# A change to a kernel

A Trainium2 kernel in raw Bass. Each change is traced through the code before it is run; then its result is given, and at the end why.

## The inputs

From the reference program:

~~~python
D_MODEL = 2048
BATCH = 1
SEQ = 256
DEPTH = 1
D_MIX = D_MODEL
HG_DK = 128
HG_DV = 128
HG_WIDTH = D_MIX // 2
HG_HEADS = HG_WIDTH // HG_DV
HG_QK = HG_HEADS * HG_DK
GDN_DK = 128
GDN_DV = 128
GDN_WIDTH = D_MIX - HG_WIDTH
GDN_HEADS = GDN_WIDTH // GDN_DV
GDN_QK = GDN_HEADS * GDN_DK
CONV_K = 4
CHUNK = 64
D_FF = 4 * D_MODEL
N_MOD = 6
EPS = 1e-6
HG_COLS = 2 * HG_QK + 2 * HG_WIDTH
GDN_CONV_CH = 2 * GDN_QK + GDN_WIDTH
GDN_COLS = GDN_CONV_CH + GDN_WIDTH + 2 * GDN_HEADS
IN_COLS = HG_COLS + GDN_COLS
MEM_LEN = 256
HEAD_DIM = 64
A_WIDTH = 3 * D_MODEL // 8
A_HEADS = A_WIDTH // HEAD_DIM
A_PATTERNS = ((128, 1), (512, 4), (2048, 16))
B_WIDTH = D_MODEL // 4
B_HEADS = B_WIDTH // HEAD_DIM
BLOCK_Q = 128
C_HEADS = 4
C_VW = 3 * D_MODEL // 8
C_DV = C_VW // C_HEADS
C_DK = C_DV // 2
C_KW = C_HEADS * C_DK
C_GATE_RANK = 16
C_GATE_TAU = 16.0
C_CHUNK = 64
MIX_WIDTH = A_WIDTH + B_WIDTH + C_VW
PROJ_WIDTH = sum(PROJ_SPLITS)
CROSS_HEADS = 4
CROSS_DH = 128
CONV_W = 3
def setup_inputs(seed=0):
    out = dict(first_inputs(seed))
    for name, value in second_inputs(seed + 1).items():
        if name != "x":
            out[name + "_2"] = value
    return out
def setup_inputs(seed=0):
    import zlib
    import numpy as np
    out = dict(_drawn_inputs(seed))
    spreads = {}
    factors = {'post_mix_norm': 2.737,
     'pre_ffn_norm': 2.821,
     'post_ffn_norm': 2.968,
     'hg_norm': 3.543,
     'gdn_norm': 4.416,
     'mem_norm_2': 7.797,
     'f_bias_2': 64.0,
     'c_gate_b_2': 4.271,
     'c_norm_2': 3.324,
     'norm_cross_2': 8.0,
     'conv_b_2': 36.177,
     'norm_ffn_2': 8.0}
    for name, (base, spread) in spreads.items():
        noise = np.random.default_rng([zlib.crc32(name.encode()), seed]).standard_normal(out[name].shape)
        drawn = base * np.exp(spread * noise) if base else spread * noise
        out[name] = __import__('jax').numpy.asarray(drawn.astype(out[name].dtype))
    for name, factor in factors.items():
        out[name] = (out[name] * factor).astype(out[name].dtype)
    return out
~~~

## The kernel

This version passes the check below. Parts that the changes do not touch are left out, as marked.

~~~python
import numpy as np
import concourse.bass as bass
from concourse import mybir
from contextlib import ExitStack
F32 = mybir.dt.float32
F32R = mybir.dt.float32r
U8 = mybir.dt.uint8
ALU = mybir.AluOpType
ACT = mybir.ActivationFunctionType
AX = mybir.AxisListType.X
ds = bass.ds
D, T = 2048, 256
KT = D // 128
TT = T // 128
CH = 128
H1, DH = 8, 128
GRP = H1 * DH
INC = 8 * GRP + 2 * H1
DFF = 4 * D
EPS = 1e-6
# ... lines 21 to 27 left out
UW = 1024
RAWN, SPN = 4, 4
# ... lines 30 to 32 left out
def mod_loads(half_row, pair, *positions):
    return {j: (half_row, pair + n) for n, j in enumerate(positions)}
# ... lines 35 to 38 left out
        self.ada, self.phase, self.mid = ada, phase, mid
# ... lines 40 to 46 left out
    u, n, done, signals = 0, len(first_loads), [1] * 4, [1] * 4
    rel = {m: ("first", x[1] + 1) if x[0] == "w" else ("mod", mod_sums[x]) for m, x in enumerate(first_loads)}
    prev = dict(end=dict(u=None, done=list(done), banks=4, width=UW, out=first_out, col=first_out[2]))
    ada = 0
# ... lines 51 to 84 left out
    tail.at = dict(u=u, n=n, ada=ada, done=list(done), signals=list(signals), prev=prev["end"])
# ... lines 86 to 102 left out
    count = (d <= 128).astype(int) + (d % 4 == 0) + (d % 16 == 0)
# ... lines 104 to 111 left out
def block_pair(nc, a, out, stop=None):
    with ExitStack() as ctx:
        sems = {}
        def S(name):
            if name not in sems:
                sems[name] = ctx.enter_context(nc.semaphore(name))
            return sems[name]
        def psb(name, shape, dt=F32):
# ... lines 120 to 126 left out
        MOD = psb("modulation", [128, 4, D])
        CF = psb("tables", [128, 6, 128])
# ... lines 129 to 132 left out
        SM = psb("small", [128, 256])
# ... lines 134 to 138 left out
        IDENT, ONES, UPPER, AFTER, NEG_T, CAUSAL = (CF[:, j, :] for j in range(6))
        LT = [("lhs_high", [128, KT, T], F32R), ("lhs_low", [128, KT, T], F32R)]
        LH, LL, P = region(*LT, ("proj", [128, TT, INC], F32))
# ... lines 142 to 146 left out
        LH2, LL2, X, Y, L2H, L2L, NAT, VEC = region(
            ("lhs2_high", [128, KT, T], F32R), ("lhs2_low", [128, KT, T], F32R),
            ("x2_rows", [128, TT, D], F32), ("y_rows", [128, TT, D], F32),
            ("hid_high", [128, 8, T], F32R), ("hid_low", [128, 8, T], F32R), ("hid_rows", [128, TT, UW], F32),
            ("vec", [128, D], F32))
# ... lines 152 to 157 left out
        PS = ctx.enter_context(nc.psum_tensor("banks", [128, 8, 512], F32))
        NARROW1 = 2 * H1
        GROUPS = [(0, 6), (6, 4), (10, 4), (14, 2)]
        FIRST_LOADS = []
        for q, (k0, nk) in enumerate(GROUPS):
# ... lines 163 to 181 left out
        first = (LH, LL)
        second = (LH2, LL2)
        hid = (L2H, L2L)
        def whole(name, out_kind, tensor, cols, lhs=second, kn=KT, hooks0=None):
            chunks = []
            for c0 in range(0, cols, UW):
                w = min(UW, cols - c0)
                chunks.append(ck(name, 0, c0, kn, w, lhs, (out_kind, tensor, c0, 0), phase=hooks0 if c0 == 0 else None))
            return chunks
        def in1(j, phase=None, ada=None, col0=0):
            return ck("w_in", 0, j * UW + col0, KT, UW - col0, first, ("copy", P, j * UW + col0, 0), phase=phase, ada=ada)
        def up1(c, step=0, phase=None, ada=None):
            return ck("w_ff1", 0, c * UW, KT, UW, second, ("relu", NAT, 0, 0), col_step=step * UW, phase=phase, ada=ada)
        def down1(c, step=0, phase=None, ada=(None, None)):
            return [ck("w_ff2", c * UW, h * UW, 8, UW, hid, ("add", Y, h * UW, 0), row_step=step * UW,
                       phase=phase if h == 0 else "none", ada=ada[h]) for h in range(2)]
# ... lines 198 to 203 left out
        def down2(c, step=0, phase=None):
            kn = min(8, (DFF2 - c * UW) // 128)
            return [ck("w_down_2", c * UW, h * UW, kn, UW, hid, ("add", X, h * UW, 0), row_step=step * UW,
                       phase=phase if h == 0 else "none") for h in range(2)]
# ... lines 208 to 210 left out
        for n, j in enumerate((6, 7, 0, 1, 2, 3)):
            for x in ((1, 2, 3, 5, 7), (1, 2, 3, 5, 6, 7))[n >= 4]:
                in_ada.setdefault(j, {})[x] = divmod(sum(len(y) for y in in_ada.values()), 8)
        segs = [(1, [in1(5, "conv0", None, 512), in1(6, "conv1", in_ada[6]), in1(7, "conv2", in_ada[7])] +
# ... lines 215 to 225 stand in the diff
            "kv": [(1, whole("w_ckv_2", "copy", KV, 2 * XH * XD, lhs=(LL2, MEML), hooks0="norm_mem"))],
            "cq": [(1, whole("w_cq_2", "copy", QX, XH * XD, hooks0="norm_cross"))],
            "co": [(1, whole("w_co_2", "add", X, D, kn=4, hooks0="cross"))],
            "ffn2": [(1, up2(0, phases=("norm_ffn2", None))), (1, up2(1, phases=("hid2", None))),
                     (4, down2(0, 1, "hid_wait") + up2(2, 1, ("hid2", None))),
                     ],
        }
# ... lines 233 to 238 stand in the diff
            SLOT_OF[id(c)] = slot_no
            slot_no += c.kn
        for n, c in enumerate(stages["mix2"][0][1]):
            c.tiles = OUT_TILES[n // 2]
        for name, part in stages.items():
# ... lines 244 to 251 left out
        RELEASE, TAIL = number(segs, FIRST_LOADS, DVE_SUMS, ("copy", P, 4 * UW, 0))
        round_of, r = {}, 0
# ... lines 254 to 258 left out
        def sp_chunk(sp, c, i):
            n = c.at["n"]
            def load(dst, src):
                nonlocal n
                if n >= RAWN:
                    kind, value = RELEASE[n - RAWN]
# ... lines 265 to 345 left out
        def out_banks(c, i, kinds):
            p = c.at["prev"]
            if p is None or p["out"][0] not in kinds:
                return
            q = c.step["prev"] if i is not None else p
            for b in range(p["banks"]):
                h, t = divmod(b, 2)
                count = val(p["done"][b], c.ddone[b], i)
                last = b == p["banks"] - 1 and p["u"] is not None
                unit = val(p["u"], c.du, i) if last else None
                yield (b, t, h, min(512, p["width"] - 512 * h), count, (S("unit_used"), unit) if last else
                       (S(f"bank_done{b}"), DONE_BUT_LAST(c, b, i)), val(p["col"], q["col"] - p["col"], i))
# ... lines 358 to 360 left out
        def act_evac(act, c, i):
            for b, t, h, w, count, (sem, value), col in out_banks(c, i, ("copy", "relu")):
                kind, dst = c.at["prev"]["out"][0:2]
                act.wait_ge(sem, value)
                lo = col + 512 * h
# ... lines 366 to 372 stand in the diff
                dve.tensor_tensor(o, o, PS[:, b, 0:w], ALU.add).then_inc(S(f"bank_free{b}"), 1)
            for b, t, h, w, count, _, _ in out_banks(c, i, ("relu",)):
                dve.wait_ge(S(f"bank_free{b}"), count)
                o = NAT[:, t, 512 * h:512 * h + w]
                dve.tensor_tensor(o, o, o, ALU.mult).then_inc(S("hid_squared"), 1)
        def pe_round(pe, r, rows, kt0, nk, i=None, step=0, f0=0):
            if r >= 4:
                pe.wait_ge(S("round_free"), val(r - 3, step, i))
            bank = PS[:, 4 + r % 4, :].rearrange("p (k t) -> p k t", k=2)
            for k in range(nk):
                for t in range(TT):
                    c0 = f0 + (kt0 + k) * 128
                    tr = nc.tensor.transpose(bank[:, k, 128 * t:128 * t + 128], rows[:, t, c0:c0 + 128], IDENT)
            tr.then_inc(S("round_ready"), 1)
        def act_round(act, r, lh, kt0, nk, i=None, step=0):
            act.wait_ge(S("round_ready"), val(r + 1, step, i))
            act.activation(lh[:, kt0:kt0 + nk, :].rearrange("p k t -> p (k t)"), PS[:, 4 + r % 4, 0:nk * T],
                           ACT.Copy).then_inc(S("round_high"), 1)
        HIGHS = {}
        def dve_round(dve, r, lh, ll, kt0, nk, nhigh, i=None, step=0, hstep=0):
            dve.wait_ge(S("round_high"), val(nhigh, hstep, i))
            dve.tensor_tensor(ll[:, kt0:kt0 + nk, :].rearrange("p k t -> p (k t)"), PS[:, 4 + r % 4, 0:nk * T],
# ... lines 395 to 416 stand in the diff
                self.eng = eng
            def __call__(self, ins):
                Chain.n += 1
                ins.then_inc(S("vector_step"), 1)
# ... lines 421 to 447 stand in the diff
        def row_vector(name, cols=D):
            return a[name].rearrange("(o n) -> o n", o=1).to_broadcast([128, cols])
        COND = COLS[:, 112:128]
# ... lines 451 to 664 left out
            def run(self, unit):
                while self.at is not None and self.at <= unit:
                    step = next(self.program, "end")
                    assert step is None or step == "end" or step > self.at
                    self.at = None if step == "end" else self.at + 1 if step is None else step
# ... lines 670 to 680 left out
            def wait(self, eng, name, count):
                eng.wait_ge(S(f"decay_{name}"), count + (0 if self.first else self.TOTAL[name]))
# ... lines 683 to 809 left out
        def cols(x, c0, n=GRP):
# ... lines 811 to 820 left out
        def bank_cols(b0, nb):
            return PS[:, b0:b0 + nb, :].rearrange("p b n -> p (b n)")
# ... lines 823 to 860 left out
        def pe_mix1(pe):
# ... lines 862 to 943 left out
            def heads(o, a_, b_, start=True, stop=True):
# ... lines 945 to 949 left out
            heads(0, XT[:, 0, :], RHS[:, 0, :]).then_inc(S("z_ready"), 1)
            pe.wait_ge(S("z_copied"), 1)
            heads(1, K21, Z[:, 0, :]).then_inc(S("c21_ready"), 1)
            pe.wait_ge(S("rhs_made"), 3)
            heads(0, XT[:, 1, :], RHS[:, 1, :]).then_inc(S("z_ready"), 1)
            heads(1, QKG[:, 0, :], Z[:, 0, :]).then_inc(S("gdn_out"), 1)
            pe.wait_ge(S("z_copied"), 2)
            for h in range(H1):
                hs = slice(128 * h, 128 * h + 128)
# ... lines 959 to 965 stand in the diff
                act.activation(MOD[:, comp, :], bank_cols(4 * comp, 4), ACT.Copy).then_inc(S("mod_copied"), 1)
            act.wait_ge(S("hg_turned"), 1)
            act.activation(LB[:, 2, :], bank_cols(4, 4), ACT.Sigmoid).then_inc(S("hg_gated"), 1)
# ... lines 969 to 1033 left out
        ADA_IN = 4 * KT
# ... lines 1035 to 1181 left out
        def with_narrow1(n, fns):
# ... lines 1183 to 1197 left out
            else:
                pe[0] = lambda pe: pe_narrow_turn(pe, 0, NARROW1)
                pe[3] = lambda pe: pe.wait_ge(S("narrow_taken"), 1)
                dve[0] = lambda dve: dve_narrow_take(dve, 0, P[:, :, 8 * GRP:8 * GRP + NARROW1], NARROW1, 0)
            return dict(pe=pe, act=act, dve=dve)
# ... lines 1203 to 1214 stand in the diff
        def dve_norm_rows(dve, link, name, dst, src, w, shift=None):
            for t in range(TT):
                dve_rstd(dve, name, t)
                for c0, c1 in ((0, D),) if t < TT - 1 else ((0, D // 2), (D // 2, D)):
                    last = dve.scalar_tensor_tensor(out=dst[:, t, c0:c1], in0=src[:, t, c0:c1], scalar=rstd(name, t),
                                                    in1=w[:, c0:c1], op0=ALU.mult, op1=ALU.mult)
                    if shift is not None:
                        link(last)
                        last = dve.tensor_tensor(dst[:, t, c0:c1], dst[:, t, c0:c1], shift[:, c0:c1], ALU.add)
                    if t == TT - 1:
                        last.then_inc(S("h_ready"), 1)
        def pool_norm_ffn1(pool):
# ... lines 1227 to 1229 left out
            pool.wait_ge(S("round_ready"), round_of["mix1"] + 8)
            pool.dma_start(X[:, :, :], a["x"].rearrange("(t p) d -> p t d", p=128)).then_inc(S("x2_in"), 16)
            pool.dma_start(VEC[:, :], row_vector("post_mix_norm")).then_inc(S("vecs_in"), 16)
# ... lines 1233 to 1267 stand in the diff
                    base, step = HID[id(c)], 4 if i is not None else 0
                    if j == 0:
                        pe.wait_ge(S("hid_squared"), val(4 * base + 4, 4 if i is not None else 0, i))
                    pe_round(pe, round_of["hid1"] + 4 * base + j, NAT, 2 * j, 2, i, step)
                return f
            def act_j(j):
                def f(act, c, i):
                    act_round(act, round_of["hid1"] + 4 * HID[id(c)] + j, L2H, 2 * j, 2, i, 4 if i is not None else 0)
                return f
            def dve_j(j):
                def f(dve, c, i):
                    r = 4 * HID[id(c)] + j
                    st = 4 if i is not None else 0
                    dve_round(dve, round_of["hid1"] + r, L2H, L2L, 2 * j, 2, nhigh_of["hid1"] + r + 1, i, st, st)
                return f
            return dict(pe=[pe_j(j) for j in range(4)], act=[act_j(j) for j in range(4)], dve=[dve_j(j) for j in range(4)])
        HID, AT = {}, {}
# ... lines 1285 to 1311 left out
        def dve_y_whole(dve, name):
            for b in range(4):
                dve.wait_ge(S(f"bank_free{b}"), AT[name]["done"][b])
        def pool_norm_in2(pool):
            pool.wait_ge(S("h_ready"), 2)
            pool.dma_start(VEC[:, :], row_vector("post_ffn_norm")).then_inc(S("vecs_in"), 16)
            pool.wait_ge(S("round_ready"), round_of["hid1_last"] + 4)
            pool.dma_start(VEC2, row_vector("norm_mix_2")).then_inc(S("vecs_in"), 16)
            pool_rstd(pool, "post_ffn")
            pool_rstd(pool, "mix_in")
            pool.wait_ge(S("rstd_ready"), MEANS_BEFORE["mix_in"] + TT)
# ... lines 1323 to 1345 stand in the diff
        FL = 3 * NA + 3 * BH * HD
# ... lines 1347 to 1350 left out
        LBF = LB[:, :, :].rearrange("p j n -> p (j n)")
# ... lines 1352 to 1358 left out
        MAXES, SUMS = SM[:, 32:48], SM[:, 48:64]
        BPS = (4, 6, 7, 5)
        MEMR = LBF[:, 0:4096].rearrange("p (t d) -> p t d", t=TT)
# ... lines 1362 to 1401 left out
        def pe_mix2(pe):
# ... lines 1403 to 1431 left out
            def value(h):
# ... lines 1433 to 1442 left out
            def attention(first_head, heads):
                for n in range(heads + 4):
                    if n < heads:
                        score(first_head + n)
                    if 2 <= n < heads + 2:
                        turn(first_head + n - 2)
# ... lines 1449 to 1463 stand in the diff
                                 start=True, stop=True).then_inc(S("distances_ready"), 1)
# ... lines 1465 to 1555 left out
        def act_mix2(act):
# ... lines 1557 to 1565 left out
            def expo(h):
                act.wait_ge(S("maxed"), h + 1)
                for t, (c0, c1) in enumerate(((0, 128), (128, 384))):
                    m = 2 * (h % 8) + t
                    last = act.activation(ER[:, h % 3, c0:c1], ER[:, h % 3, c0:c1], ACT.Exp, bias=MAXES[:, m:m + 1],
                                          accum_out=SUMS[:, m:m + 1])
# ... lines 1572 to 1577 left out
            def attention(first_head, heads):
                for n in range(heads + 2):
                    if n >= 2:
                        ptcopy(first_head + n - 2)
                    if n < heads:
# ... lines 1583 to 1593 stand in the diff
            qk_copy(0)
            yield 20
# ... lines 1596 to 1644 left out
            for b in range(4):
                act.wait_ge(S(f"bank_free{b}"), AT["w_out_ab"]["done"][b])
            for t in range(TT):
                act.activation(P2[:, t, RC:RC + 768], P2[:, t, RC:RC + 768], ACT.Silu).then_inc(S("gla_gate"), 1)
# ... lines 1649 to 1658 stand in the diff
        def log_sigmoid_args(dve, link, x, neg, ab):
            link(dve.tensor_scalar(neg, x, -1.0, None, ALU.mult))
            link(dve.tensor_tensor(ab, x, neg, ALU.max))
        def dve_mix2(dve):
# ... lines 1663 to 1694 left out
            def attention(first_head, heads):
                for n in range(heads + 4):
                    if n >= 4:
                        output(first_head + n - 4)
                    if n < heads:
# ... lines 1700 to 1706 stand in the diff
            yield from attention(0, AH)
# ... lines 1708 to 1798 left out
        def pool_norm_mem(pool):
            pool_rstd(pool, "mem")
            pool.wait_ge(S("unit_used"), AT["norm_mem"]["u"])
            pool.dma_start(VEC2, row_vector("norm_cross_2")).then_inc(S("vecs_in"), 16)
            pool_rstd(pool, "cross_in")
        def act_norm_mem(act):
            act_split(act, "norm_mem", LL2)
# ... lines 1806 to 1812 stand in the diff
            dve_y_whole(dve, "norm_mem")
            dve_rows_ready(dve)
            dve.wait_ge(S("vecs_in"), 80)
            dve_norm_rows(dve, link, "cross_in", Y, X, VEC2)
# ... lines 1817 to 1823 stand in the diff
        XQT = YF[:, 0:1024].rearrange("p (h t) -> p h t", h=XH)
# ... lines 1825 to 1919 left out
        def pool_norm_ffn2(pool):
            pool.wait_ge(S("h_ready"), 6)
            pool.dma_start(VEC[:, :], row_vector("norm_ffn_2")).then_inc(S("vecs_in"), 16)
# ... lines 1923 to 1940 stand in the diff
            HID[id(c)] = n
        waits2 = [c for _, cs in segs for c in cs if c.phase == "hid_wait" and c.w is a["w_down_2"]]
# ... lines 1943 to 1945 left out
        def hid2_step(j, nk, last_j=7):
# ... lines 1947 to 1952 left out
            def act_f(act, c=None, i=None):
# ... lines 1954 to 1956 left out
                dst, func, done = ((GT, ACT.Silu, "gate_silu"), (L2H, ACT.Copy, "hid_high2"))[j % 2]
# ... lines 1958 to 1992 left out
                    dve.tensor_tensor(g, g, bank[:, 0:nk, :], ALU.mult).then_inc(S("round_free"), 1)
# ... lines 1994 to 2001 left out
        steps = [hid2_step(j, 2) for j in range(8)]
# ... lines 2003 to 2005 left out
        hid2 = dict(pe=spread(0), act=spread(1), dve=spread(2))
        last_steps = [hid2_step(j, 2 if j < 2 else 1, 3) for j in range(4)]
        def all_of(n):
            def f(eng):
                for s in last_steps:
                    s[n](eng)
# ... lines 2012 to 2016 left out
        def wait_hidden(pe, c, i):
            if c.w is a["w_ff2"]:
                wait_hid(pe, c, i)
# ... lines 2020 to 2053 stand in the diff
            lane = Lane(MIX2[which](eng))
            def run(c, j, i):
                fns = PHASES.get(c.phase, {}).get(which, [])
                if 0 <= j < len(fns) and fns[j]:
                    fns[j](eng, *(() if c.phase not in TURNED and c.phase != "hid_wait" else (c, i)))
                if id(c) in SLOT_OF and SLOT_OF[id(c)] + j >= 0:
                    lane.run(SLOT_OF[id(c)] + j)
                elif c.phase == "norm_mem":
                    assert lane.at is None
            return run
        def stream(chunk_fn, eng, *more):
            for iters, chunks in segs:
# ... lines 2066 to 2068 left out
                else:
                    with eng.Fori(0, iters) as i:
                        for c in chunks:
                            chunk_fn(eng, c, i, *more)
        block = ctx.enter_context(nc.Block())
        @block.sync
# ... lines 2075 to 2080 stand in the diff
            stream(act_chunk, act, hooks_for("act", act), act_evac)
            act_end(act)
# ... lines 2083 to 2116 left out
        add(name, array if name in _WHOLE else array[0])
# ... lines 2118 to 2127 left out
~~~

## The check

Each version is built for the chip and then run in the instruction-level simulator with its race detector on. The run must end, and the outputs must be finite and agree with the reference within bounds. A version can fail by a data race, a semaphore race, a deadlock, NaN or inf, wrong values, a read of memory that it has not written, or a refusal by the build. The simulator fills memory that was never written with NaN and refuses most reads of bytes that still belong to an earlier tile. The race detector takes semaphore waits and drains, with what follows from them, as order. Queue order serves between TensorE's matmuls and transposes, except in the row-tile case below; on another engine it does not order a compute instruction's write after an earlier compute instruction's read, whatever the distance. It also counts as data races, when nothing orders them, two engines on one PSUM bank and 32-partition quadrant, reads included; two matmuls from different row tiles of one tiling mode into one bank and quadrant; and two Pool instructions in which different Q7 cores both read or both write the same 16 partitions, the cores being counted from each operand's start partition. A wait on an engine's compute instruction covers its earlier compute instructions. Most reads of SBUF or PSUM bytes last written under another tensor's name are refused, padding included.

## Change 1, to the kernel above

~~~diff
--- before.py
+++ after.py
@@ -215,11 +215,11 @@
                  [in1(j, None, in_ada[j]) for j in range(4)])]
         in_segs = len(segs)
         stages = {
-            "mix1": [(1, whole("w_out", "copy", Y, D, hooks0="mix1"))],
-            "ffn1": [(1, [up1(0, phase="norm_ffn1", ada=mod_loads(6, 4, 1, 3, 5, 7))]), (1, [up1(1, phase="hid1")]),
+            "mix1": [(1, whole("w_out", "post", Y, D, hooks0="mix1"))],
+            "ffn1": [(1, [up1(0, phase="norm_ffn1", ada=mod_loads(6, 4, 1, 3, 5, 7))]), (1, [up1(1, phase="hid1", ada=mod_loads(7, 0, 0, 1, 2, 3))]),
                      (6, down1(0, 1, "hid_wait") + [up1(2, 1, "hid1")]),
-                     (1, down1(6, phase="hid_wait", ada=(mod_loads(7, 0, 1, 3), mod_loads(7, 2, 1, 3)))),
-                     (1, down1(7, phase="hid1_last", ada=(mod_loads(7, 4, 1, 3), mod_loads(7, 6, 1, 3))))],
+                     (1, down1(6, phase="hid_wait", ada=(mod_loads(7, 4, 1, 3), mod_loads(7, 6, 1, 3)))),
+                     (1, down1(7, phase="hid1_last"))],
             "in2": [(1, whole("w_in_2", "copy", P2, INC2 - 8, hooks0="norm_in2"))],
             "mix2": [(1, [ck("w_out_2", r0, h * UW, kn, UW, (P2R, P2R), ("add", X, h * UW, 0), phase=ph if h == 0 else None)
                           for r0, kn, ph in ((0, 10, "w_out_ab"), (1280, 6, "w_out_c")) for h in range(2)])],
@@ -233,6 +233,9 @@
         stages["ffn2"][2] = (3, down2(0, 1, "hid_wait") + up2(2, 1, ("hid2", None)))
         stages["ffn2"] += [(1, down2(3, phase="hid_wait") + up2(5, 0, ("hid2", None))),
                            (1, down2(4, phase="hid_wait")), (1, down2(5, phase="hid2_last"))]
+        stages["ffn1"][-1][1][1].phase = "ffn1_tail"
+        stages["co"][0][1][1].phase = "co_tail"
+        stages["ffn2"][-1][1][1].phase = "ffn2_tail"
         OUT_TILES = [256 * k for k in range(6)] + [2304 + 256 * k for k in range(4)], [1536, 1792, 3328, 3584, 3848, 4104]
         SLOT_OF, slot_no = {}, 0
         for c in stages["in2"][0][1] + stages["mix2"][0][1]:
@@ -366,7 +369,15 @@
                 o = dst[:, t, lo:lo + w] if isinstance(lo, int) else dst[:, t, ds(lo, w)]
                 act.activation(o, PS[:, b, 0:w], ACT.Relu if kind == "relu" else ACT.Copy).then_inc(
                     S(f"bank_free{b}"), 1)
+            for b, t, h, w, count, (sem, value), col in out_banks(c, i, ("post",)):
+                act.wait_ge(sem, value)
+                act_square(act, "post_mix", b + 4 * (col // UW), PS[:, b, 0:w], PARTS["post_mix"][:, t, col // 512 + h:col // 512 + h + 1])
         def dve_evac(dve, c, i):
+            for b, t, h, w, count, (sem, value), col in out_banks(c, i, ("post",)):
+                dve.wait_ge(sem, value)
+                dve.wait_ge(S("squares_summed"), SQUARES_BEFORE["post_mix"] + b + 4 * (col // UW) + 1)
+                dve.tensor_tensor(Y[:, t, col + 512 * h:col + 512 * h + w], PS[:, b, 0:w],
+                                  MOD[:, 0, col + 512 * h:col + 512 * h + w], ALU.mult).then_inc(S(f"bank_free{b}"), 1)
             for b, t, h, w, count, (sem, value), col in out_banks(c, i, ("add",)):
                 dve.wait_ge(sem, value)
                 o = c.at["prev"]["out"][1][:, t, col + 512 * h:col + 512 * h + w]
@@ -395,22 +406,34 @@
                               lh[:, kt0:kt0 + nk, :].rearrange("p k t -> p (k t)").bitcast(F32),
                               ALU.subtract).then_inc(S("round_free"), 1)
         nhigh_of = {nm: r - 20 for nm, r in round_of.items()}
-        def pe_split(pe, name, rows, nk=KT, ready=None):
-            halves = ready and ready[0] is S("h_ready") and ready[1] > 1
+        def pe_split(pe, name, rows, nk=KT, ready=None, first=0, wait=True):
             if ready:
-                pe.wait_ge(ready[0], ready[1] - 1 if halves else ready[1])
+                pe.wait_ge(*ready)
             r0 = round_of[name]
-            for j in range(0, nk, 2):
-                if halves and j == nk // 2:
-                    pe.wait_ge(*ready)
-                pe_round(pe, r0 + j // 2, rows, j, min(2, nk - j))
-            pe.wait_ge(S("round_free"), r0 + (nk + 1) // 2)
-        def act_split(act, name, lh, nk=KT):
-            for j in range(0, nk, 2):
-                act_round(act, round_of[name] + j // 2, lh, j, min(2, nk - j))
-        def dve_split(dve, name, lh, ll, nk=KT):
-            for j in range(0, nk, 2):
-                dve_round(dve, round_of[name] + j // 2, lh, ll, j, min(2, nk - j), nhigh_of[name] + j // 2 + 1)
+            for j in range(first, first + nk, 2):
+                pe_round(pe, r0 + j // 2, rows, j, 2)
+            if wait:
+                pe.wait_ge(S("round_free"), r0 + (first + nk) // 2)
+        def tile_waits(name, *steps):
+            def wait(k):
+                def f(pe):
+                    pe.wait_ge(S("round_free"), round_of[name] + k // 2 + 1)
+                return f
+            def both(f, g):
+                def run(pe):
+                    f(pe)
+                    g(pe)
+                return run
+            fns = [wait(k) if k % 2 == 0 else None for k in range(KT)]
+            for k, f in steps:
+                fns[k] = both(f, fns[k]) if fns[k] else f
+            return fns
+        def act_split(act, name, lh, nk=KT, first=0):
+            for j in range(first, first + nk, 2):
+                act_round(act, round_of[name] + j // 2, lh, j, 2)
+        def dve_split(dve, name, lh, ll, nk=KT, first=0):
+            for j in range(first, first + nk, 2):
+                dve_round(dve, round_of[name] + j // 2, lh, ll, j, 2, nhigh_of[name] + j // 2 + 1)
         class Chain:
             n = 0
             def __init__(self, eng):
@@ -421,27 +444,65 @@
                 self.eng.wait_ge(S("vector_step"), Chain.n)
         NORMS = ["norm_in", "hg_heads", "gdn_heads", "post_mix", "pre_ffn", "post_ffn", "mix_in", "gla_heads", "mem",
                  "cross_in", "ffn2_in", "final"]
-        def act_squares(act, name, rows, n=D):
-            m, q = NORMS.index(name), NSQ.index(name)
-            for t in range(TT):
-                act.wait_ge(S("rows_ready"), 2 * q - 1 + t)
-                sq = act.activation(PS[:, 4:8, :].rearrange("p b n -> p (b n)"), rows[:, t, :], ACT.Square,
-                                    accum_out=SM[:, 2 * m + t:2 * m + t + 1])
-                sq.then_inc(S("squares_summed"), 1)
-                act.wait_ge(S("squares_summed"), 2 * q + t + 1)
         NSQ = [n for n in NORMS if not n.endswith("heads")]
+        JOINT = ("post_mix", "post_ffn", "ffn2_in", "final")
+        SQUARES = dict(post_mix=8, pre_ffn=4, post_ffn=6, mix_in=4, ffn2_in=6, final=6)
+        PARTS = {n: SM[:, c0:c0 + TT * m].rearrange("p (t j) -> p t j", t=TT) for n, c0, m in (
+            ("post_mix", 64, 4), ("pre_ffn", 72, 2), ("post_ffn", 76, 3), ("mix_in", 82, 2), ("ffn2_in", 64, 3), ("final", 70, 3))}
+        def before(counts):
+            return {n: sum(counts(x) for x in NORMS[:m]) for m, n in enumerate(NORMS)}
+        SQUARES_BEFORE = before(lambda n: SQUARES.get(n, TT) if n in NSQ else 0)
+        ROWS_BEFORE = before(lambda n: dict(pre_ffn=4, mix_in=4, mem=TT, cross_in=TT).get(n, 0))
+        MEANS_BEFORE = before(lambda n: 1 if n.endswith("heads") or n in JOINT else TT)
+        JUNK = PS[:, 4:8, :].rearrange("p b n -> p (b n)")
         def rstd(name, t):
             m = NORMS.index(name)
             return SM[:, 2 * m + t:2 * m + t + 1]
-        MEANS_BEFORE = {n: sum(1 if x.endswith("heads") else TT for x in NORMS[:m]) for m, n in enumerate(NORMS)}
+        def act_square(act, name, n, src, total):
+            act.activation(JUNK[:, 0:src.shape[1]], src, ACT.Square, accum_out=total).then_inc(S("squares_summed"), 1)
+            act.wait_ge(S("squares_summed"), SQUARES_BEFORE[name] + n + 1)
+        def act_squares(act, name, rows):
+            for t in range(TT):
+                act.wait_ge(S("rows_ready"), ROWS_BEFORE[name] + t + 1)
+                act_square(act, name, t, rows[:, t, :], rstd(name, t))
+        def act_squares_first_half(act, name, rows, c):
+            for t in range(TT):
+                for b in (t, 2 + t):
+                    act.wait_ge(S(f"bank_free{b}"), c.at["done"][b])
+                act_square(act, name, t, rows[:, t, 0:UW], PARTS[name][:, t, 0:1])
+        def act_squares_last_half(act, name, rows, done):
+            for b in range(4):
+                h, t = divmod(b, 2)
+                act.wait_ge(S(f"bank_free{b}"), done[b])
+                act_square(act, name, TT + b, rows[:, t, UW + 512 * h:UW + 512 * h + 512], PARTS[name][:, t, 1 + h:2 + h])
+        def act_squares_pieces(act, name, rows):
+            for n in range(4):
+                t, h = divmod(n, 2)
+                act.wait_ge(S("rows_ready"), ROWS_BEFORE[name] + n + 1)
+                act_square(act, name, n, rows[:, t, UW * h:UW * h + UW], PARTS[name][:, t, h:h + 1])
         def dve_rstd(dve, name, t=None, stat=None, n=D):
             if stat is None:
-                dve.wait_ge(S("squares_summed"), 2 * NSQ.index(name) + t + 1)
+                dve.wait_ge(S("squares_summed"), SQUARES_BEFORE[name] + t + 1)
                 stat = rstd(name, t)
             dve.tensor_scalar(stat, stat, 1.0 / n, EPS, ALU.mult, ALU.add).then_inc(S("mean_ready"), 1)
             dve.wait_ge(S("rstd_ready"), MEANS_BEFORE[name] + (t or 0) + 1)
+        def dve_rstd_joint(dve, link, name):
+            m = NORMS.index(name)
+            stat = SM[:, 2 * m:2 * m + TT]
+            dve.wait_ge(S("squares_summed"), SQUARES_BEFORE[name] + SQUARES[name])
+            link(dve.tensor_reduce(stat, PARTS[name], AX, ALU.add))
+            dve.tensor_scalar(stat, stat, 1.0 / D, EPS, ALU.mult, ALU.add).then_inc(S("mean_ready"), 1)
+            dve.wait_ge(S("rstd_ready"), MEANS_BEFORE[name] + 1)
+        def dve_rstd_pieces(dve, link, name, t):
+            part, stat = PARTS[name], rstd(name, t)
+            dve.wait_ge(S("squares_summed"), SQUARES_BEFORE[name] + 2 * t + 2)
+            link(dve.tensor_tensor(stat, part[:, t, 0:1], part[:, t, 1:2], ALU.add))
+            dve.tensor_scalar(stat, stat, 1.0 / D, EPS, ALU.mult, ALU.add).then_inc(S("mean_ready"), 1)
+            dve.wait_ge(S("rstd_ready"), MEANS_BEFORE[name] + t + 1)
         def pool_rstd(pool, name, stat=None):
-            for t, x in enumerate([rstd(name, t) for t in range(TT)] if stat is None else [stat]):
+            m = NORMS.index(name)
+            stats = [SM[:, 2 * m:2 * m + TT]] if name in JOINT else [rstd(name, t) for t in range(TT)]
+            for t, x in enumerate(stats if stat is None else [stat]):
                 pool.wait_ge(S("mean_ready"), MEANS_BEFORE[name] + t + 1)
                 nc.gpsimd.tensor_tensor(x, x, MINUS_HALF[:, 0:x.shape[1]], ALU.pow).then_inc(S("rstd_ready"), 1)
         MINUS_HALF = SM[:, 240:256]
@@ -959,7 +1020,7 @@
                 nc.tensor.matmul(slot(0, h), QKG[:, 1, hs], Z[:, 1, hs], start=True, stop=False)
                 mm = nc.tensor.matmul(slot(0, h), QK21[:, hs], Z[:, 0, hs], start=False, stop=True)
             mm.then_inc(S("gdn_out"), 1)
-            pe_split(pe, "mix1", P, ready=(S("mix1_ready"), 1))
+            pe_split(pe, "mix1", P, ready=(S("mix1_ready"), 1), wait=False)
         def act_mix1(act):
             for comp in range(2):
                 act.wait_ge(S("mod_summed"), comp + 1)
@@ -1203,12 +1264,24 @@
         REL = MODF[0:33, 7680:7680 + AH + 384]
         VEC2 = NAT[:, :, :].rearrange("p t n -> p (t n)")
         TURNED = ("hid1", "hid2")
-        def dve_residual(dve, link, name, coef):
-            for t in range(TT):
-                dve_rstd(dve, name, t)
-                link(dve.scalar_tensor_tensor(out=Y[:, t, :], in0=Y[:, t, :], scalar=rstd(name, t), in1=coef,
-                                              op0=ALU.mult, op1=ALU.mult))
-                dve.tensor_tensor(X[:, t, :], X[:, t, :], Y[:, t, :], ALU.add).then_inc(S("rows_ready"), 1)
+        def dve_residual(dve, link, name, rows):
+            dve_rstd_joint(dve, link, name)
+            for t in range(TT):
+                for h in range(2):
+                    cs = slice(UW * h, UW * h + UW)
+                    dve.scalar_tensor_tensor(out=X[:, t, cs], in0=rows[:, t, cs], scalar=rstd(name, t), in1=X[:, t, cs],
+                                             op0=ALU.mult, op1=ALU.add).then_inc(S("rows_ready"), 1)
+        def dve_norm_half(dve, link, name, h, w, shift=None):
+            cs = slice(UW * h, UW * h + UW)
+            for t in range(TT):
+                if h == 0 and name not in JOINT:
+                    dve_rstd_pieces(dve, link, name, t)
+                last = dve.scalar_tensor_tensor(out=Y[:, t, cs], in0=X[:, t, cs], scalar=rstd(name, t), in1=w[:, cs],
+                                                op0=ALU.mult, op1=ALU.mult)
+                if shift is not None:
+                    link(last)
+                    last = dve.tensor_tensor(Y[:, t, cs], Y[:, t, cs], shift[:, cs], ALU.add)
+            last.then_inc(S("h_ready"), 1)
         def dve_rows_ready(dve):
             for t in range(TT):
                 dve.memset(SM[:, 232 + t:233 + t], 0.0).then_inc(S("rows_ready"), 1)
@@ -1233,35 +1306,54 @@
             pool.dma_start(VEC2, row_vector("pre_ffn_norm")).then_inc(S("vecs_in"), 16)
             pool_rstd(pool, "post_mix")
             pool_rstd(pool, "pre_ffn")
-        def act_norm_ffn1(act):
-            act_squares(act, "post_mix", Y)
-            act_squares(act, "pre_ffn", X)
-            act_split(act, "norm_ffn1", LH2)
-        def pe_mod_sum(pe, name, row, steps):
+        def pe_mod_sum(pe, row, steps):
             pe.wait_ge(S("ada_used"), steps)
             for b in range(4):
-                pe.wait_ge(S(f"bank_free{b}"), AT[name]["done"][b])
-                mm = nc.tensor.matmul(PS[:, b, :], ONES, MOD[:, row, 512 * b:512 * b + 512], start=True, stop=True)
+                mm = nc.tensor.matmul(PS[:, 4 + b, :], ONES, MOD[:, row, 512 * b:512 * b + 512], start=True, stop=True)
             mm.then_inc(S("mod_summed"), 1)
-        def pe_norm_ffn1(pe):
-            pe_mod_sum(pe, "norm_ffn1", 2, ADA_IN + KT)
-            pe_split(pe, "norm_ffn1", Y, ready=(S("h_ready"), 2))
-        def dve_norm_ffn1(dve):
-            link = Chain(dve)
-            for b in range(4):
-                dve.wait_ge(S(f"bank_free{b}"), AT["norm_ffn1"]["done"][b])
-            dve_rows_ready(dve)
+        def norm_steps(name, squares, residual, w, shift=None, more=()):
+            h0 = H_BEFORE[name]
+            def pe_first(pe):
+                pe_split(pe, name, Y, 8, ready=(S("h_ready"), h0 + 1), wait=False)
+            def pe_second(pe):
+                pe_split(pe, name, Y, 8, ready=(S("h_ready"), h0 + 2), first=8, wait=False)
+            def act_first(act):
+                squares(act)
+                act_split(act, name, LH2, 8)
+            def act_second(act):
+                act_split(act, name, LH2, 8, first=8)
+            def dve_first(dve):
+                link = Chain(dve)
+                residual(dve, link)
+                dve_norm_half(dve, link, NORM_OF[name], 0, w, shift)
+                dve_split(dve, name, LH2, LL2, 8)
+            def dve_half(dve):
+                dve_norm_half(dve, Chain(dve), NORM_OF[name], 1, w, shift)
+            def dve_second(dve):
+                dve_split(dve, name, LH2, LL2, 8, first=8)
+                for f in more:
+                    f(dve)
+            return dict(pe=tile_waits(name, (0, pe_first), (4, pe_second)), act=[act_first, None, None, None, act_second],
+                        dve=[dve_first, dve_half, None, None, dve_second])
+        H_BEFORE = dict(norm_ffn1=0, norm_in2=2, norm_ffn2=8)
+        NORM_OF = dict(norm_ffn1="pre_ffn", norm_in2="mix_in", norm_ffn2="ffn2_in")
+        def pe_mod2(pe):
+            pe_mod_sum(pe, 2, ADA_IN + KT)
+        def dve_mod2(dve):
             dve.wait_ge(S("vecs_in"), 32)
-            dve.wait_ge(S("x2_in"), 16)
             dve.tensor_tensor(MOD[:, 0, :], MOD[:, 0, :], VEC[:, :], ALU.mult)
             dve.wait_ge(S("mod_summed"), 3)
-            link(dve.scalar_tensor_tensor(out=MOD[:, 2, :], in0=bank_cols(0, 4), scalar=1.0, in1=VEC2, op0=ALU.add,
-                                          op1=ALU.mult))
-            dve_residual(dve, link, "post_mix", MOD[:, 0, :])
-            dve_norm_rows(dve, link, "pre_ffn", Y, X, MOD[:, 2, :], MOD[:, 1, :])
-            dve_split(dve, "norm_ffn1", LH2, LL2)
+            dve.scalar_tensor_tensor(out=MOD[:, 2, :], in0=bank_cols(4, 4), scalar=1.0, in1=VEC2, op0=ALU.add,
+                                     op1=ALU.mult)
+        def residual_ffn1(dve, link):
+            dve.wait_ge(S("x2_in"), 16)
+            dve_residual(dve, link, "post_mix", Y)
+        def clear_y(dve):
+            dve.wait_ge(S("round_free"), round_of["norm_ffn1"] + 8)
             dve.memset(Y[:, :, :], 0.0).then_inc(S("y_cleared"), 1)
             dve.wait_ge(S("y_cleared"), 1)
+        norm_ffn1 = norm_steps("norm_ffn1", lambda act: act_squares_pieces(act, "pre_ffn", X), residual_ffn1, MOD[:, 2, :],
+                               MOD[:, 1, :], more=[clear_y])
         def hid1_fns(nk):
             def pe_j(j):
                 def f(pe, c, i):
@@ -1323,23 +1415,34 @@
             pool.memset(REL[32:33, 0:AH], 1.0).then_inc(S("cleared"), 1)
             pool.dma_start(REL[0:32, 0:AH], a["rel_table_2"]).then_inc(S("rel_in"), 16)
             pool.dma_start(REL[0:33, AH:AH + 384], a["distances"]).then_inc(S("rel_in"), 16)
-        def act_norm_in2(act):
-            act_squares(act, "post_ffn", Y)
-            act_squares(act, "mix_in", X)
-            act_split(act, "norm_in2", LH2)
-        def pe_norm_in2(pe):
-            pe_mod_sum(pe, "norm_in2", 3, ADA_IN + 3 * KT)
-            pe_split(pe, "norm_in2", Y, ready=(S("h_ready"), 4))
-        def dve_norm_in2(dve):
-            link = Chain(dve)
+        FFN1_TAIL = stages["ffn1"][-1][1][1]
+        ZROWS = MOD[:, 0:TT, :]
+        def pe_ffn1_tail(pe):
+            pe_mod_sum(pe, 3, ADA_IN + 3 * KT)
+        def act_ffn1_tail(act):
+            act.wait_ge(S("mod_copied"), 3)
+            act_squares_first_half(act, "post_ffn", Y, FFN1_TAIL)
+        def dve_ffn1_gate(dve):
+            dve.wait_ge(S("vecs_in"), 48)
+            dve.wait_ge(S("mod_summed"), 4)
+            dve.tensor_tensor(MOD[:, 3, :], bank_cols(4, 4), VEC[:, :], ALU.mult).then_inc(S("mod_copied"), 1)
+        def dve_ffn1_rows(dve):
+            dve.wait_ge(S("mod_copied"), 3)
+            for t in range(TT):
+                dve.tensor_tensor(ZROWS[:, t, 0:UW], Y[:, t, 0:UW], MOD[:, 3, 0:UW], ALU.mult)
+        def residual_in2(dve, link):
             dve_y_whole(dve, "norm_in2")
-            dve_rows_ready(dve)
+            for b in range(4):
+                h, t = divmod(b, 2)
+                cs = slice(UW + 512 * h, UW + 512 * h + 512)
+                last = dve.tensor_tensor(ZROWS[:, t, cs], Y[:, t, cs], MOD[:, 3, cs], ALU.mult)
+            link(last)
             dve.wait_ge(S("vecs_in"), 64)
-            dve.wait_ge(S("mod_summed"), 4)
-            link(dve.tensor_tensor(MOD[:, 3, :], bank_cols(0, 4), VEC[:, :], ALU.mult))
-            dve_residual(dve, link, "post_ffn", MOD[:, 3, :])
-            dve_norm_rows(dve, link, "mix_in", Y, X, VEC2)
-            dve_split(dve, "norm_in2", LH2, LL2)
+            dve_residual(dve, link, "post_ffn", ZROWS)
+        def squares_in2(act):
+            act_squares_last_half(act, "post_ffn", Y, AT["norm_in2"]["done"])
+            act_squares_pieces(act, "mix_in", X)
+        norm_in2 = norm_steps("norm_in2", squares_in2, residual_in2, VEC2)
         SH = AH + BH
         NA = AH * HD
         QA, KA, VA, QB, KB, VB = 0, NA, 2 * NA, 3 * NA, 3 * NA + BH * HD, 3 * NA + 2 * BH * HD
@@ -1449,15 +1552,15 @@
                     if n >= 4:
                         value(first_head + n - 4)
                     yield
-            yield 4
+            yield 10
             pe_narrow(pe, 1, second, NARROW, round_of["norm_in2"] + 8)
-            yield 8
+            yield 12
             pe_narrow_turn(pe, 1, NARROW)
             pe.wait_ge(S("cleared"), 2)
             pe.wait_ge(S("rel_in"), 32)
             for h in range(AH):
-                if h % 2 == 0:
-                    yield 9 + h // 2
+                if h % 3 == 0:
+                    yield 13 + h // 3
                 if h >= 2:
                     pe.wait_ge(S("distance_row"), h - 1)
                 nc.tensor.matmul(PS[:, 6 + h % 2, 0:384], REL[:, h:h + 1].to_broadcast([33, 128]), REL[:, AH:AH + 384],
@@ -1583,11 +1686,11 @@
                         expo(first_head + n)
                     yield
             act_narrow_high(act, 1, 3, NARROW)
-            yield 4
+            yield 10
             act_narrow_copy(act, 1, NARROW)
             for h in range(AH):
-                if h % 2 == 0:
-                    yield 9 + h // 2
+                if h % 3 == 0:
+                    yield 13 + h // 3
                 act.wait_ge(S("distances_ready"), h + 1)
                 act.activation(TOE[:, h, :], PS[:, 6 + h % 2, 0:384], ACT.Copy).then_inc(S("distance_row"), 1)
             yield 18
@@ -1649,10 +1752,10 @@
             for t in range(TT):
                 yield
                 act.wait_ge(S("mem_in"), 32)
-                act.wait_ge(S("rows_ready"), 2 * NSQ.index("mem") - 1 + t)
+                act.wait_ge(S("rows_ready"), ROWS_BEFORE["mem"] + t + 1)
                 act.activation(MEM_SQUARE, MEMR[:, t, :], ACT.Square, accum_out=rstd("mem", t)).then_inc(
                     S("squares_summed"), 1)
-                act.wait_ge(S("squares_summed"), 2 * NSQ.index("mem") + t + 1)
+                act.wait_ge(S("squares_summed"), SQUARES_BEFORE["mem"] + t + 1)
             yield 116
             for r in range(5, 8):
                 out_high(r)
@@ -1700,7 +1803,7 @@
                         logits(first_head + n)
                     yield
             dve_narrow_low(dve, 1, NARROW)
-            yield 8
+            yield 12
             dve_narrow_take(dve, 1, P2[:, :, TAIL2:TAIL2 + 8], NARROW, 16)
             yield 37
             dve.wait_ge(S("bias_a_in"), 16 * AH)
@@ -1806,7 +1909,7 @@
             act.wait_ge(S("round_free"), round_of["norm_mem"] + 8)
             act_squares(act, "cross_in", X)
         def pe_norm_mem(pe):
-            pe_split(pe, "norm_mem", MEMR, ready=(S("h_ready"), 6))
+            pe_split(pe, "norm_mem", MEMR, ready=(S("h_ready"), 6), wait=False)
         def dve_norm_mem(dve):
             link = Chain(dve)
             dve_split(dve, "norm_mem", LL2, MEML)
@@ -1817,7 +1920,7 @@
         def act_norm_cross(act):
             act_split(act, "norm_cross", LH2)
         def pe_norm_cross(pe):
-            pe_split(pe, "norm_cross", Y, ready=(S("h_ready"), 8))
+            pe_split(pe, "norm_cross", Y, ready=(S("h_ready"), 8), wait=False)
         def dve_norm_cross(dve):
             dve_split(dve, "norm_cross", LH2, LL2)
         YF = Y[:, :, :].rearrange("p t d -> p (t d)")
@@ -1923,18 +2026,18 @@
             pool_rstd(pool, "ffn2_in")
             pool.wait_ge(S("h_ready"), 10)
             pool.dma_start(VEC[:, :], row_vector("norm_final_2")).then_inc(S("vecs_in"), 16)
-        def act_norm_ffn2(act):
-            act_squares(act, "ffn2_in", X)
-            act_split(act, "norm_ffn2", LH2)
-        def pe_norm_ffn2(pe):
-            pe_split(pe, "norm_ffn2", Y, ready=(S("h_ready"), 10))
-        def dve_norm_ffn2(dve):
-            link = Chain(dve)
-            dve_y_whole(dve, "norm_ffn2")
-            dve_rows_ready(dve)
+        CO_TAIL, FFN2_TAIL = stages["co"][0][1][1], stages["ffn2"][-1][1][1]
+        def act_co_tail(act):
+            act.wait_ge(S("round_free"), round_of["cross"] + 2)
+            act_squares_first_half(act, "ffn2_in", X, CO_TAIL)
+        def residual_ffn2(dve, link):
             dve.wait_ge(S("vecs_in"), 96)
-            dve_norm_rows(dve, link, "ffn2_in", Y, X, VEC[:, :])
-            dve_split(dve, "norm_ffn2", LH2, LL2)
+            dve_rstd_joint(dve, link, "ffn2_in")
+        norm_ffn2 = norm_steps("norm_ffn2", lambda act: act_squares_last_half(act, "ffn2_in", X, AT["norm_ffn2"]["done"]),
+                               residual_ffn2, VEC)
+        def act_ffn2_tail(act):
+            act.wait_ge(S("round_free"), r)
+            act_squares_first_half(act, "final", X, FFN2_TAIL)
         GT = MOD[:, 2, :].rearrange("p (k t) -> p k t", k=8)
         turns2 = [c for _, cs in segs for c in cs if c.phase == "hid2"]
         for c, n in zip(turns2, (0, 1, 4)):
@@ -2020,34 +2123,41 @@
             else:
                 pe.wait_ge(S("hid_low2"), val(LOWS_BEFORE[id(c)], 4 if i is not None else 0, i))
         phases = [*[(f"conv{n}", with_narrow1(n, conv_fns(n))) for n in range(3)],
-                  ("mix1", dict(pe=[pe_mix1], act=[None, act_mix1], dve=[None, dve_mix1])),
-                  ("norm_ffn1", dict(pe=[pe_norm_ffn1], act=[act_norm_ffn1], dve=[dve_norm_ffn1])),
+                  ("mix1", dict(pe=tile_waits("mix1", (0, pe_mix1), (11, pe_mod2)), act=[None, act_mix1],
+                                dve=[None, dve_mix1] + [None] * 8 + [dve_mod2])),
+                  ("norm_ffn1", norm_ffn1),
                   ("hid1", hid1_fns(4)), ("hid_wait", dict(pe=[wait_hidden])), ("hid1_last", last_hid1()),
-                  ("norm_in2", dict(pe=[pe_norm_in2], act=[act_norm_in2], dve=[dve_norm_in2])),
-                  ("norm_mem", dict(pe=[pe_norm_mem], act=[act_norm_mem], dve=[dve_norm_mem])),
-                  ("norm_cross", dict(pe=[pe_norm_cross], act=[act_norm_cross], dve=[dve_norm_cross])),
+                  ("ffn1_tail", dict(pe=[None, pe_ffn1_tail], act=[None, None, act_ffn1_tail],
+                                     dve=[None, dve_ffn1_gate, None, dve_ffn1_rows])),
+                  ("norm_in2", norm_in2),
+                  ("norm_mem", dict(pe=tile_waits("norm_mem", (0, pe_norm_mem)), act=[act_norm_mem], dve=[dve_norm_mem])),
+                  ("norm_cross", dict(pe=tile_waits("norm_cross", (0, pe_norm_cross)), act=[act_norm_cross], dve=[dve_norm_cross])),
                   ("cross", dict(pe=[pe_cross], act=[act_cross], dve=[dve_cross])),
-                  ("norm_ffn2", dict(pe=[pe_norm_ffn2], act=[act_norm_ffn2], dve=[dve_norm_ffn2])),
+                  ("norm_ffn2", norm_ffn2), ("co_tail", dict(act=[act_co_tail])), ("ffn2_tail", dict(act=[act_ffn2_tail])),
                   ("hid2", hid2), ("hid2_last", hid2_last)]
         POOL = {"mix1": pool_mix1, "norm_ffn1": pool_norm_ffn1, "norm_in2": pool_norm_in2, "mix2": pool_mix2,
                 "norm_mem": pool_norm_mem, "norm_ffn2": pool_norm_ffn2}
         pool_order = list(POOL)
         def act_end(act):
-            act_squares(act, "final", X)
+            act_squares_last_half(act, "final", X, TAIL.at["done"])
         def dve_end(dve):
             link = Chain(dve)
             dve_evac(dve, TAIL, None)
-            for b in range(4):
-                dve.wait_ge(S(f"bank_free{b}"), TAIL.at["done"][b])
-            dve_rows_ready(dve)
+            dve_rstd_joint(dve, link, "final")
             dve.wait_ge(S("vecs_in"), 112)
-            dve_norm_rows(dve, link, "final", Y, X, VEC[:, :])
+            for t in range(TT):
+                for cs in (slice(0, UW), slice(UW, D)):
+                    dve.scalar_tensor_tensor(out=Y[:, t, cs], in0=X[:, t, cs], scalar=rstd("final", t), in1=VEC[:, cs],
+                                             op0=ALU.mult, op1=ALU.mult).then_inc(S("h_ready"), 1)
         def pool_end(pool):
             pool_rstd(pool, "final")
-            for t in range(TT):
-                pool.wait_ge(S("h_ready"), 11 + t)
-                pool.dma_start(out[128 * t:128 * t + 128, :], Y[:, t, :]).then_inc(S("out_written"), 16)
-            pool.wait_ge(S("out_written"), 32)
+        def sp_end(sp):
+            for n in range(4):
+                t, h = divmod(n, 2)
+                sp.wait_ge(S("h_ready"), 11 + n)
+                sp.dma_start(out[128 * t:128 * t + 128, UW * h:UW * h + UW], Y[:, t, UW * h:UW * h + UW]).then_inc(
+                    S("out_written"), 16)
+            sp.wait_ge(S("out_written"), 64)
         PHASES = dict(phases)
         MIX2 = dict(pe=pe_mix2, act=act_mix2, dve=dve_mix2)
         def hooks_for(which, eng):
@@ -2075,6 +2185,7 @@
         def _(sp):
             sp_first(sp)
             stream(sp_chunk, sp)
+            sp_end(sp)
         @block.scalar
         def _(act):
             act_first(act)
~~~

### Trace

1. Hunks in order.
- Stages: `w_out` output becomes kind "post"; mod loads for half row 7 move to `up1(1)` and `down1(6)`, and `down1(7)` loses its loads.
- Three last chunks get phases `ffn1_tail`, `co_tail`, `ffn2_tail`.
- `act_evac`/`dve_evac`: "post" banks 0..3 are squared by ACT into JUNK (bank 4), then scaled by DVE into Y with `MOD[:, 0]`.
- Splits: `pe_split`, `tile_waits`, `first` and `wait` arguments, semaphore `round_free`.
- Norm bookkeeping: `SQUARES`, `PARTS` in SM columns 64..85, `ROWS_BEFORE`, `MEANS_BEFORE`, joint and piecewise rstd.
- `pe_mix1`: no final wait.
- `dve_residual`, `dve_norm_half`: X, Y, `rows_ready`, `h_ready`.
- `pe_mod_sum` moves to banks 4..7; `norm_steps`, `pe_mod2`, `dve_mod2`, `clear_y`.
- `ffn1_tail` hooks: VEC, `vecs_in`, `mod_summed`, `mod_copied`, MOD rows 0, 1 and 3.
- Mix2 slots move; mem waits are renumbered; norm_mem and norm_cross use `wait=False`.
- `norm_ffn2`, tails, end: `sp_end` writes four output pieces.

2. Loads. Half row 7 before: pairs 0..7 in `down1(6)` and `down1(7)`. After: pairs 0..3 at positions 0..3 of `up1(1)`, then 4,5 and 6,7 in `down1(6)`. All eight pairs remain, and they finish before `down1(7)`, so `ADA_IN + 3 * KT` = 112 keeps its total. The release counts come from `number`, whose body is partly left out.

3. The "post" evacuation. ACT waits for the bank, squares it, increments `squares_summed`. For b=0, col=0, DVE waits for 2+0+0+1 = 3; for b=3, col=1024, it waits for 2+3+4+1 = 10. `SQUARES_BEFORE["post_mix"]` is 2 from `norm_in`. Thus ACT's read of the bank precedes DVE's read, and `bank_free` comes once, from DVE. The PARTS column is `col // 512 + h` = 0..3 for each t. The two readers of one bank are ordered by the `squares_summed` wait.

4. Does DVE read `MOD[:, 0]` before its own product from `dve_mod2` is complete? The product has no increment. The later weight tiles of the chunk are prepared after hook 10, PE consumes them, and the "post" evacuation waits on PE's `bank_done` or `unit_used`. If DVE prepares the low weight halves, as the names suggest, that chain covers the product; those lines are left out.

5. `pe_mod2` at tile 11 overwrites banks 4..7. Tile 10's wait gives `round_free` of base+6 only. Can rounds 6 and 7 still be read? The `ada_used` wait of 80 names increments made late in this stage; their position and engine are left out. If DVE makes one after `dve_mix1`, its rounds are covered. Likewise DVE's hook 10 waits for PE's hook 11; the order of hook and weight preparation is left out. Neither is shown to fail.

6. Counts. `rows_ready`: pre_ffn 4, mix_in 4, so mem waits for 9 and 10, and cross_in for 11 and 12. The former formula gave mem 9 and 10 as well. `mean_ready`: post_mix starts at 4, pre_ffn at 5, post_ffn at 7, mix_in at 8; `pool_rstd` issues one for joint names and where a `stat` is passed, and two for others. `h_ready`: 2, 4, 6, 8, 10, then 11..14 at the end, each met by `dve_norm_half`, `dve_norm_rows` or `dve_end`. `squares_summed`: post_ffn issues 2+4 = 6, matching its joint wait. PARTS ranges live at once do not overlap: 64..71, 72..75, 76..81, 82..85.

7. VEC and `vecs_in`. `pool_norm_ffn1` issues VEC and VEC2, for 32. `dve_mod2` waits for the full 32, so both have landed. Next, `pool_norm_in2`:
`pool.wait_ge(S("h_ready"), 2)`, then VEC `.then_inc(S("vecs_in"), 16)`, which brings the sum to 48;
`pool.wait_ge(S("round_ready"), round_of["hid1_last"] + 4)`, then VEC2 `.then_inc(S("vecs_in"), 16)`, which brings it to 64.
Pool does not wait on `vecs_in` between them.

8. The removed code waited only for 64 here, so both transfers were needed and their order was immaterial. The new `dve_ffn1_gate` has `dve.wait_ge(S("vecs_in"), 48)` and then reads `VEC[:, :]`. Can VEC2's transfer be issued before this wait passes? The gate is hook 1 of the second half of `down1(7)`. The `hid1_last` transposes belong to the first half, one chunk earlier, and their `round_ready` releases Pool. Nothing makes Pool wait for the gate: `pool_rstd` for post_ffn follows the VEC2 issue. So both transfers may be outstanding.

9. Does queue order rescue it? Per the Trainium skill's page on DMA bandwidth and descriptors, two DMAs are unordered even on one queue, and two in flight sharing one semaphore can satisfy an intermediate count with the later one's increments. With base 32, a mixture of increments from VEC and VEC2 can reach 48 while VEC is unfinished. The long feed-forward between the issues makes that unlikely in time, but no wait ties VEC's completion to anything before VEC2. Its only printed observer is this ambiguous count.

10. Are other partial waits alike? `vecs_in` 80 for cross_in: the sixth transfer follows `pool_rstd(pool, "cross_in")`, which needs `mean_ready` from DVE after its wait of 80, so it cannot assist. Count 96: the seventh transfer needs `h_ready` 10, produced after the wait. Count 112 is the last. Only 48 is exposed.

11. Remaining tail places. `act_ffn1_tail` waits for `mod_copied` 3, thus after DVE reads banks 4..7, before its JUNK write. `dve_ffn1_rows` reads Y columns 0..1023 after DVE's adds; the evacuation position is left out. `clear_y` waits for all eight rounds before the memset. `sp_end` waits for the sum of four output transfers, 64. The joint reduction takes `[128, 2, 3]` or `[128, 2, 4]` to `[128, 2]` and is linked before `tensor_scalar`.

12. Weighing. Steps 4, 5 and 11 rest on left-out lines and show no certain fault. In step 8 the two transfers and the wait are printed: the 48 wait can be met by increments of either of two unordered transfers. It would also leave the VEC read unordered with its write, but the ambiguous wait is the first cause. The forecast is that the detector rejects that wait as a semaphore race.

Verdict before the run: it fails with a semaphore race (chance of passing: 22 in 100).

### Result

The version failed with a semaphore race.

~~~text
SemaphoreRace: DVE (I-6027) waits for semaphore $229 vecs_in >= 48, which can be met by Pool (I-18158) (incremented it to 48) and also by Pool (I-18160) (incremented it to 64): on hardware the wait may pass after either.
~~~

## Trying a fix

Step 8 found it: DVE's wait in `dve_ffn1_gate` for `vecs_in` >= 48 (I-6027) is meant for VEC's transfer (I-18158), but VEC2's (I-18160, to 64) may also meet it. Pool must see 48 before issuing VEC2; step 10 clears the other waits.

~~~diff
--- before.py
+++ after.py
@@ -1409,4 +1409,5 @@
             pool.dma_start(VEC[:, :], row_vector("post_ffn_norm")).then_inc(S("vecs_in"), 16)
             pool.wait_ge(S("round_ready"), round_of["hid1_last"] + 4)
+            pool.wait_ge(S("vecs_in"), 48)
             pool.dma_start(VEC2, row_vector("norm_mix_2")).then_inc(S("vecs_in"), 16)
             pool_rstd(pool, "post_ffn")
~~~

VEC2's increment now follows the increments that the gate counts, so 48 can only mean that VEC has landed; all totals stay. Pool waits only for its own three earlier transfers, so no cycle arises. The remaining risk is a second fault hidden by this one, in the left-out order of hooks, weight preparation and evacuation around `dve_ffn1_rows` or `pe_mod2`. A pass is more likely than not. Chance of passing: 77 in 100.

The patched version deadlocked.

~~~text
DeadlockException: Deadlock detected!
simulate(): machine quiescent with 8 timeline(s) still parked — deadlock:
  The program has branches, so an instruction said to be still to come may never run.
  Core 0: ACT is stuck at I-4183 (EventSemaphore, just before kernel.py:462): round_free (Sem118) is 146 and must be >= 166. Everything found on this core that adds to it has run; DVE I-8098 (TensorTensor, kernel.py:2097) is the last in program order.
  Core 0: PL is stuck at I-18235 (TensorTensor, kernel.py:507): mean_ready (Sem202) is 16 and must be >= 17. DVE I-8126 (TensorScalarPtr, kernel.py:494) would add 1, but comes 1 instruction after I-8124, where DVE is stuck.
[cut]
~~~

### A second try, on top of the first

The first fault is gone; another that it hid now shows. ACT waits for `round_free` >= 166, but every increment found has run and the count is 146. The fitting printed line is `act.wait_ge(S("round_free"), r)` in `act_ffn2_tail`, which change 1 added. Likely the left-out sum behind `r` allots 20 rounds that are never run. Pool's wait for `mean_ready` 17 is the consequence: DVE's `dve_rstd_joint` needs ACT's squares. The message is cut. The wait must order JUNK's write after the last rounds, and `bank_free` already does: PE's first half of `down2(5)` needs the low halves made in those rounds, and DVE's adds follow that half. `act_squares_first_half` waits for these adds, so the faulty line can go. `act_co_tail` uses `round_of["cross"] + 2`, a named count that was reached.

~~~diff
--- before.py
+++ after.py
@@ -2038,5 +2038,4 @@
                                residual_ffn2, VEC)
         def act_ffn2_tail(act):
-            act.wait_ge(S("round_free"), r)
             act_squares_first_half(act, "final", X, FFN2_TAIL)
         GT = MOD[:, 2, :].rearrange("p (k t) -> p k t", k=8)
~~~

ACT now stops only for the `bank_free` counts of the first half, which DVE and PE reach without ACT's squares; the final joint sum then gets its six increments, and `mean_ready` reaches 17. The risk is that a left-out line breaks the chain from the last rounds to the adds and leaves JUNK's write in a race, or that a further fault at the end shows. The printed waits favour a pass. Chance of passing: 80 in 100.

The patched version passed the check.

The run confirms that both faults are gone; the patched version was not run on a chip. Pool's wait cures the first and gives up the overlap of the VEC and VEC2 loads. Dropping the unreachable wait cures the second; no run tested that edit alone. Three points there were guesses at left-out lines: the source of `r`, the contents of `c.at["done"]`, and that PE's first half of `down2(5)` waits for the low halves of the last rounds. "ACT now stops only for the `bank_free` counts of the first half" is false: `act_end` also waits for `TAIL.at["done"]`.

## Why change 1 failed

An intermediate count on a shared DMA semaphore shows that a load has landed only if the next load's increments are ordered after the wait, or after the increments that the wait counted. Before the change the one total over both loads protected the VEC read, because it needed every increment of each. The ground on a chip is the unordered completion of DMAs, given in the Trainium skill's page on DMA bandwidth and descriptors. A chip could read an unfinished VEC. The long gap makes this unlikely in time, but no wait excludes it (not run).

The second fault has another rule: a wait must not ask for more than all the increments on its semaphore add up to. If it does, its engine stops for good, and so do the engines that need its later work. Before the change ACT had no such wait at this place: its final squares waited for `rows_ready`, which DVE raised after the `bank_free` counts.

The trace in hindsight. The verdict was right about the first failure. Steps 7 and 8 decided it, and step 9 gave the arithmetic. The last sentence of step 9 goes too far: the wait for 64 in `residual_in2` also counts VEC's increments, though it comes only after the read. Recounted: mem waits 9 and 10, `mean_ready` bases 4, 5, 7 and 8, and 64 + 48 = 112 all hold. Steps 2, 4, 5 and 11 rested partly on left-out lines. The patched version keeps the code of steps 4, 5 and 11, so the checker's pass closes those doubts for the simulator only. The trace never examined `act.wait_ge(S("round_free"), r)`; step 11 lists the tail places without it. With the semaphore race absent, the version would still have failed there, by a deadlock. The value of `r` is set in left-out lines, so the code shown could raise the question but not settle the count.

To carry over. When a wait on a shared DMA semaphore is moved earlier or lowered from a total to an intermediate count, check whether the next DMA on that semaphore can be issued before the wait has passed. If it can, wait for the total over both loads, give each load its own semaphore, or hold the next DMA back until the first has landed. For each new wait, also check that the increments on its semaphore can add up to its count.
